# A change to a kernel

A Trainium2 kernel in Tile for eight cores. Each change is traced through the code before it is run; then its result is given, and at the end why.

## The inputs

From the reference program:

~~~python
D_MODEL = 1024
BATCH = 1
SEQ = 512
DEPTH = 1
N_FOURIER_GROUPS = 4
FOURIER_GROUP_DIM = 128
FOURIER_WIDTH = N_FOURIER_GROUPS * FOURIER_GROUP_DIM
DIL_PATTERNS = ((128, 1), (512, 4), (2048, 16))
N_DIL_GROUPS = 3
HEADS_PER_DIL_GROUP = 4
DIL_HEAD_DIM = 64
DIL_HEADS = N_DIL_GROUPS * HEADS_PER_DIL_GROUP
DIL_WIDTH = DIL_HEADS * DIL_HEAD_DIM
DIL_OUT_WIDTH = HEADS_PER_DIL_GROUP * DIL_HEAD_DIM
MEM_LEN = 256
MEM_HEADS = 4
MEM_HEAD_DIM = 128
MEM_WIDTH = MEM_HEADS * MEM_HEAD_DIM
N_BRANCHES = 3
COL_A_END = FOURIER_WIDTH
COL_B_END = COL_A_END + 3 * DIL_WIDTH
COL_C_END = COL_B_END + MEM_WIDTH
COL_TOTAL = COL_C_END + N_BRANCHES * D_MODEL
REL_BUCKETS = 32
REL_MAX_DIST = 1024
PEER_HEADS = 8
PEER_KEYS = 128
PEER_EXPERTS = PEER_KEYS * PEER_KEYS
PEER_QUERY_DIM = 128
PEER_HALF = PEER_QUERY_DIM // 2
PEER_TOPK = 16
PEER_CHUNK = 128
ALPHA = (2.0 * DEPTH) ** 0.25
BETA = (8.0 * DEPTH) ** -0.25
LN_EPS = 1e-5
NEG_INF = -1e30
_drawn_inputs = setup_float32
def setup_float32(seed: int = 0) -> dict:
    key = jax.random.key(0)
    ks = jax.random.split(key, 24)
    f32 = jnp.float32
    def nrm(k, shape, scale):
        return jax.random.normal(k, shape, f32) * scale
    return {
        "x": nrm(ks[0], (BATCH, SEQ, D_MODEL), 1.0),
        "mem": nrm(ks[1], (BATCH, MEM_LEN, D_MODEL), 1.0),
        "rel_bias": nrm(ks[2], (REL_BUCKETS, DIL_HEADS), 0.5),
        "ln0_g": 1.0 + nrm(ks[3], (D_MODEL,), 0.02),
        "ln0_b": nrm(ks[4], (D_MODEL,), 0.02),
        "w_in": nrm(ks[5], (DEPTH, D_MODEL, COL_TOTAL), D_MODEL ** -0.5),
        "b_in": nrm(ks[6], (DEPTH, COL_TOTAL), 0.02),
        "w_a": nrm(ks[7], (DEPTH, FOURIER_WIDTH, D_MODEL), FOURIER_WIDTH ** -0.5),
        "w_b": nrm(ks[8], (DEPTH, DIL_OUT_WIDTH, D_MODEL), DIL_OUT_WIDTH ** -0.5),
        "w_c": nrm(ks[9], (DEPTH, MEM_WIDTH, D_MODEL), MEM_WIDTH ** -0.5),
        "w_mem_kv": nrm(ks[10], (DEPTH, D_MODEL, 2 * MEM_WIDTH), D_MODEL ** -0.5),
        "w_o": nrm(ks[11], (DEPTH, D_MODEL, D_MODEL), BETA * D_MODEL ** -0.5),
        "ln1_g": 1.0 + nrm(ks[12], (DEPTH, D_MODEL), 0.02),
        "ln1_b": nrm(ks[13], (DEPTH, D_MODEL), 0.02),
        "w_pq": nrm(ks[14], (DEPTH, D_MODEL, PEER_HEADS * PEER_QUERY_DIM), D_MODEL ** -0.5),
        "sub_keys1": nrm(ks[15], (DEPTH, PEER_KEYS, PEER_HALF), PEER_HALF ** -0.5),
        "sub_keys2": nrm(ks[16], (DEPTH, PEER_KEYS, PEER_HALF), PEER_HALF ** -0.5),
        "u_tab": nrm(ks[17], (DEPTH, PEER_EXPERTS, D_MODEL), D_MODEL ** -0.5),
        "v_tab": nrm(ks[18], (DEPTH, PEER_EXPERTS, D_MODEL), BETA),
        "ln2_g": 1.0 + nrm(ks[19], (DEPTH, D_MODEL), 0.02),
        "ln2_b": nrm(ks[20], (DEPTH, D_MODEL), 0.02),
    }
def setup_float32(seed=0):
    import zlib
    import numpy as np
    out = dict(_drawn_inputs(seed))
    spreads = {}
    factors = {'b_in': 3.191, 'ln2_g': 2.836, 'ln2_b': 2.949}
    for name, (base, spread) in spreads.items():
        noise = np.random.default_rng([zlib.crc32(name.encode()), seed]).standard_normal(out[name].shape)
        drawn = base * np.exp(spread * noise) if base else spread * noise
        out[name] = __import__('jax').numpy.asarray(drawn.astype(out[name].dtype))
    for name, factor in factors.items():
        out[name] = (out[name] * factor).astype(out[name].dtype)
    return out
def setup_inputs():
    return {k: jnp.asarray(v).astype(jnp.bfloat16) for k, v in setup_float32(0).items()}
~~~

## The kernel

This version passes the check below. Parts that the changes do not touch are left out, as marked.

~~~python
import math
import numpy as np
import ml_dtypes
import concourse.bass as bass
import concourse.tile as tile
from concourse import mybir, masks
BF = mybir.dt.bfloat16
F32 = mybir.dt.float32
U32 = mybir.dt.uint32
AF = mybir.ActivationFunctionType
ALU = mybir.AluOpType
AX = mybir.AxisListType
P = 128
ALPHA = 2.0 ** 0.25
EPS = 1e-5
# ... lines 16 to 19 left out
def _bucket(rel):
    half, max_exact = 16, 8
# ... lines 22 to 49 left out
def _dft_seq():
# ... lines 51 to 53 left out
    for h in range(2):
        cols = tok[h * 256:(h + 1) * 256]
# ... lines 56 to 71 left out
def kernel(tc, ins, outs):
    nc = tc.nc
    out = outs[0]
    PE, DVE, ACT, POOL, SP = nc.tensor, nc.vector, nc.scalar, nc.gpsimd, nc.sync
    ohd = nc.inline_tensor(_onehot_table(), name="ohtab")
    dftd = nc.inline_tensor(_dft_seq(), name="dftseq")
    cbd = nc.inline_tensor(_const_bf(), name="constbf")
    x = ins["x"][0, :, :]
    w_in = ins["w_in"][0, :, :]
    b_in = ins["b_in"][0, :]
    pid = nc.partition_id()
    half = pid // 4
    u = pid % 4
    from contextlib import ExitStack
    es = ExitStack()
    with es:
        per = es.enter_context(tc.sbuf_pool(name="per", bufs=1))
        big = es.enter_context(tc.sbuf_pool(name="big", bufs=1))
        mid_cm = tc.sbuf_pool(name="mid", bufs=1, side="right")
        mid = mid_cm.__enter__()
        ps = es.enter_context(tc.psum_pool(name="ps", bufs=1))
# ... lines 93 to 98 stand in the diff
            return mm([P, 1024], BF, "tp", 2)
        def a2a(outap, inap, **kw):
            with tc.collective(replica_groups=GROUPS, shared_outs=[outap], sems=1) as cc:
                (recv,) = cc.sems
                inc = cc.remote_dma_broadcast_einops(outap, inap, remote_sem=recv, **kw)
# ... lines 104 to 168 stand in the diff
        def hankel(start, m):
            v = flat[bass.ds(start, m * 256)].rearrange("(t c) -> t c", c=256)[:, 0:P]
            v = v.unsqueeze(0).to_broadcast([P, m, P])
            pairs = [list(e) for e in v.ap]
            pairs[0] = [1, P]
            return bass.AP(v.tensor, v.offset, pairs)
# ... lines 175 to 192 stand in the diff
        wc = mid.tile([P, 4, 1024], BF, name="wc")
# ... lines 194 to 277 stand in the diff
            for kk in range(4):
                for m in range(2):
                    k = k2 * 4 + kk
                    PE.transpose(tp[:, kk * 256 + m * P:kk * 256 + (m + 1) * P], memt[:, m, k * P:(k + 1) * P], ident)
            ACT.copy(memT[:, k2 * 4:(k2 + 1) * 4, :].rearrange("p k c -> p (k c)"), tp[:])
# ... lines 283 to 306 left out
        def scoreB(l):
            sc = mm([P, 1024], F32, "sc", 1)
# ... lines 309 to 316 left out
            DVE.tensor_reduce(out=nm[:], in_=sc[:, 0:768], axis=AX.X, op=ALU.max, negate=True)
            pe = early.tile([P, 768], BF, name="pe", bufs=2)
            den = early.tile([P, 1], F32, name="den", bufs=2)
            ACT.activation(pe[:], sc[:, 0:768], AF.Exp, bias=nm[:], accum_out=den[:])
            rd = early.tile([P, 1], F32, name="rd", bufs=2)
# ... lines 322 to 355 stand in the diff
            cl = slice(l * P, (l + 1) * P)
            PE.matmul(scc[:, 0:256], qcT[:, cl], KcT[:, :], start=True, stop=True)
            nm = early.tile([P, 1], F32, name="nmc", bufs=2)
            DVE.tensor_reduce(out=nm[:], in_=scc[:, 0:256], axis=AX.X, op=ALU.max, negate=True)
# ... lines 360 to 369 left out
        gsend = early.tile([P, 8, 3, 64], BF, name="gsend")
        def gate(b):
            pz = proj(lambda k: wG[:, k, b, :], full, 128, 512)
            ACT.activation(gsend[:, :, b, :], pz[:].rearrange("p (s t) -> p s t", s=8), AF.Tanh, bias=bGh[:, b:b + 1], scale=0.5)
# ... lines 374 to 379 left out
        def pvB(l):
            tp = tpt()
            for m in range(6):
                PE.transpose(tp[:, m * P:(m + 1) * P], peB[l][:, m * P:(m + 1) * P], ident)
            pT = early.tile([P, 6, P], BF, name="pT", bufs=2)
            DVE.tensor_copy(out=pT[:].rearrange("p m c -> p (m c)"), in_=tp[:, 0:768])
            return pT
        def pvB2(l, pT):
            po = mm()
            for m in range(6):
                vv = V0[:, m, :] if m < 4 else V12[:, l, m - 4, :]
                PE.matmul(po[0:64, 0:P], vv, pT[:, m, :], start=(m == 0), stop=(m == 5))
            for hh in range(2):
                DVE.tensor_copy(out=osend[0:64, hh * 4 + l * 2:hh * 4 + l * 2 + 2, 2, :], in_=po[0:64, 0:P].rearrange("p (a t) -> p a t", a=2))
        def pvC(l):
            tp = tpt()
# ... lines 396 to 398 left out
            ACT.copy(pT[:].rearrange("p m c -> p (m c)"), tp[:, 0:256])
            return pT
        def pvC2(l, pT):
            po = mm()
            for m in range(2):
                PE.matmul(po[:, 0:P], Vc[:, m, :], pT[:, m, :], start=(m == 0), stop=(m == 1))
# ... lines 405 to 429 stand in the diff
        rso = early.tile([P, 1], F32, name="rso")
        rstd(rso[0:64, :], mvo[0:64, 1:2], 64)
        xor = early.tile([64, 1024], F32, name="xor")
        DVE.tensor_scalar(xor[:], xo[:], mvo[0:64, 0:1], rso[0:64, :], ALU.subtract, ALU.mult)
        pxo = mm()
        for k in range(8):
            PE.transpose(pxo[:, k * 64:(k + 1) * 64], xor[:, k * P:(k + 1) * P], identf[0:64, 0:64])
        xresT = per.tile([P, 8, 64], F32, name="xresT")
        ga0 = early.tile([P, 16], F32, name="ga0")
# ... lines 439 to 444 stand in the diff
            for k in range(8):
                PE.transpose(tp[:, k * P:(k + 1) * P], uraws[i][:, k * P:(k + 1) * P], ident)
            if i % 2 == 0:
# ... lines 448 to 462 stand in the diff
        oselb = per.tile([P, 2, 64], BF, name="oselb")
        ov = orecv[:].rearrange("p (h u) f -> p h u f", h=2)
        DVE.tensor_copy(out=osel[:].rearrange("p u b t -> p u (b t)"), in_=ov[:, bass.ds(half, 1), :, 0:128].rearrange("p h u f -> p (h u) f"))
        ovb = orecv[0:64, :, 128:192].rearrange("p (h u e) f -> p h u e f", h=2, e=2)
        for e in range(2):
            DVE.tensor_copy(out=oselb[e * 64:(e + 1) * 64, :, :], in_=ovb[:, bass.ds(half, 1), :, e, :].rearrange("p h u f -> p (h u) f"))
        msum = []
        gv = grecv[:].rearrange("p r (b t) -> p r b t", b=3)
        for b, w in enumerate((wa, wc, wb)):
            nu = 4 if b < 2 else 2
            py = mm()
# ... lines 474 to 479 left out
            msum.append(mb)
# ... lines 481 to 483 left out
        DVE.tensor_add(mT[:], msum[0][:], msum[2][:])
        pmo = mm()
# ... lines 486 to 493 stand in the diff
            return ap.unsqueeze(2).to_broadcast([P, 8, n])
        xs2 = late.tile([P, 2, 8, 64], F32, name="xs2", tag="k4")
        DVE.scalar_tensor_tensor(out=xs2[:, 0, :, :], in0=pmo[:].rearrange("p (k t) -> p k t", k=8), scalar=0.5, in1=xresT[:], op0=ALU.mult, op1=ALU.add)
        ACT.activation(xs2[:, 1, :, :], xs2[:, 0, :, :], AF.Square)
        pst = mm([P, 1024], F32, "sc", 1)
# ... lines 499 to 501 left out
        x1 = xs2[:, 0, :, :]
        mean = pst[:, 0:64]
        msq = late.tile([P, 64], F32, name="msq")
        ACT.activation(msq[:], mean, AF.Square)
        DVE.tensor_tensor(out=x1, in0=x1, in1=bk(mean, 64), op=ALU.subtract)
# ... lines 507 to 517 stand in the diff
        h1f = late.tile([P, 8, 512], BF, name="h1f")
        a2a(h1f[:], hhl[:, 0, :, :].rearrange("p k t -> p (k t)"), repeat="R p f -> S p R f")
        resf = late.tile([P, 8, 64], F32, name="resf", tag="g2", bufs=8)
        POOL.tensor_scalar_mul(resf[:], h1T[:], ALPHA)
        reshl = late.tile([P, 2, 8, 64], BF, name="reshl")
        POOL.tensor_copy(out=reshl[:, 0, :, :], in_=resf[:])
# ... lines 524 to 531 stand in the diff
                for k in range(8):
                    PE.matmul(pq[:, h * 64:(h + 1) * 64], wpq[:, k, h * P:(h + 1) * P], hhl[:, j, k, :], start=(j == 0 and k == 0), stop=(j == 1 and k == 7))
        qhi = late.tile([P, 512], BF, name="qhi")
        ACT.copy(qhi[:], pq[:])
        qlo = late.tile([P, 512], BF, name="qlo")
        DVE.tensor_tensor(out=qlo[:], in0=pq[:], in1=qhi[:], op=ALU.subtract)
# ... lines 538 to 549 left out
        late2 = es.enter_context(tc.sbuf_pool(name="late2", bufs=1, side="right", reuse_waits="tile"))
        Vt = late.tile([P, 16, 1024], BF, name="Vt")
        vr = ins["v_tab"][0, :, :].rearrange("(i j) d -> j i d", j=P)
        for i in range(4):
            SP.dma_start(out=Vt[:, i * 4:(i + 1) * 4, :], in_=vr[:, i * 4:(i + 1) * 4, :])
        act = late.tile([P, 16, 8, 64], BF, name="act")
        h1v = h1f[:].rearrange("p r (k t) -> p r k t", k=8)
        def ux(i):
            pu = mm()
# ... lines 559 to 565 stand in the diff
        for hh in range(4):
            for s in range(2):
# ... lines 568 to 570 left out
                DVE.match_replace(out=wk[:], in_to_replace=vals[:, hh, s, 0:8], in_values=sv, imm_value=-3e38)
# ... lines 572 to 580 stand in the diff
        ic = late.tile([P, 4, 16], U32, name="ic")
        for hh in range(4):
            cv = cand[:, hh, :]
# ... lines 584 to 588 left out
            DVE.max_index(out=ic[:, hh, 8:16], in_max=top[:, hh, 8:16], in_values=wk[:])
# ... lines 590 to 599 stand in the diff
        DVE.tensor_single_scalar(ab[:, 0, :], dec[:, 2, :], 5, ALU.logical_shift_right)
# ... lines 601 to 618 stand in the diff
            for hg in range(2):
                hs = slice(hg * 64, (hg + 1) * 64)
                PE.transpose(tp[hs, f * 64:(f + 1) * 64], lists[hs, f, :], ident[hs, hs])
        DVE.tensor_copy(out=lT[:].rearrange("p f t -> p (f t)"), in_=tp[:, 0:192])
        grs = [late2.tile([P, 8, 16, 16], BF, name="gr%d" % q) for q in range(4)]
        ohs = {}
        def onehots(q):
            ts = slice(q * 16, (q + 1) * 16)
            ohB = late2.tile([P, P, 16], BF, name="ohB", bufs=2)
            DVE.tensor_tensor(out=ohB[:], in0=iota16[:], in1=lT[:, 1, ts].unsqueeze(1).to_broadcast([P, P, 16]), op=ALU.is_equal)
            ohA = late2.tile([P, P, 16], BF, name="ohA", bufs=2)
            DVE.tensor_tensor(out=ohA[:], in0=iota16[:], in1=lT[:, 0, ts].unsqueeze(1).to_broadcast([P, P, 16]), op=ALU.is_equal)
            DVE.tensor_tensor(out=ohA[:], in0=ohA[:], in1=lT[:, 2, ts].unsqueeze(1).to_broadcast([P, P, 16]), op=ALU.mult)
            ohs[q] = (ohB, ohA)
        def gmat(q):
            ohB, ohA = ohs[q]
            gs = late2.tile([P, 8, 16, 16], BF, name="gs", bufs=2)
            for t4 in range(4):
                gp = mm()
                for tt in range(4):
                    t = t4 * 4 + tt
                    PE.matmul(gp[:, tt * P:(tt + 1) * P], ohB[:, :, t], ohA[:, :, t], start=True, stop=True)
                o = gs[:].rearrange("p s i t -> p t (s i)")[:, t4 * 4:(t4 + 1) * 4, :]
                ACT.copy(o, gp[:].rearrange("p (t e) -> p t e", t=4))
            a2a(grs[q][:].rearrange("p r i t -> p r (i t)"), gs[:].rearrange("p r i t -> p r (i t)"), rearrange="R p S f -> S p R f")
        gas = {}
        def gamul(q):
            gas[q] = late2.tile([P, 16, 8, 16], BF, name="ga", bufs=2)
            DVE.tensor_tensor(out=gas[q][:], in0=act[:, :, :, q * 16:(q + 1) * 16], in1=grs[q][:].rearrange("p r i t -> p i r t"), op=ALU.mult)
        onehots(0)
        gmat(0)
        ux(11)
        ux(12)
# ... lines 652 to 678 stand in the diff
        reds = {}
        def reduce1(q):
            pr = mm([P, 1024], F32, "sc", 1)
            acc = pr[:, 0:128]
# ... lines 683 to 692 left out
        def reduce2(q):
            pr, x2, xr2 = reds[q]
            st = pr[:, 512:544]
            PE.matmul(st, onesf[:, :], xr2[:].rearrange("p s t -> p (s t)"), start=True, stop=True)
            x2c = x2[:, 0, :, :]
            msq = late.tile([P, 16], F32, name="msq2", bufs=2)
            ACT.activation(msq[:], st[:, 0:16], AF.Square)
            DVE.tensor_tensor(out=x2c, in0=x2c, in1=bk(st[:, 0:16], 16), op=ALU.subtract)
# ... lines 701 to 719 stand in the diff
        def outp(q):
            for r in range(4):
                for a in range(2):
# ... lines 723 to 739 stand in the diff
        ogather(3)
        outp(3)
~~~

## The check

Each version is built for the chip and then run in the instruction-level simulator with its race detector on. The run must end, and the outputs must be finite and agree with the reference within bounds. A version can fail by a data race, a semaphore race, a deadlock, NaN or inf, wrong values, a read of memory that it has not written, or a refusal by the build. The simulator fills memory that was never written with NaN and refuses most reads of bytes that still belong to an earlier tile. Tile gives a tile its slot at its first write; tiles of one tag take their slots in the order in which the code first writes them, while other ready work may be reordered; a deadlock over slots is found when the kernel is built. The race detector takes semaphore waits and drains, with what follows from them, as order. Queue order serves between TensorE's matmuls and transposes, except in the row-tile case below; on another engine it does not order a compute instruction's write after an earlier compute instruction's read, whatever the distance. It also counts as data races, when nothing orders them, two engines on one PSUM bank and 32-partition quadrant, reads included; two matmuls from different row tiles of one tiling mode into one bank and quadrant; and two Pool instructions in which different Q7 cores both read or both write the same 16 partitions, the cores being counted from each operand's start partition. A wait on an engine's compute instruction covers its earlier compute instructions. Most reads of SBUF or PSUM bytes last written under another tensor's name are refused, padding included.

## Change 1, to the kernel above

~~~diff
--- before.py
+++ after.py
@@ -93,6 +93,7 @@
         dram = es.enter_context(tc.tile_pool(name="dram", bufs=1, space=bass.MemoryType.DRAM))
         early_cm = tc.sbuf_pool(name="early", bufs=1)
         early = early_cm.__enter__()
+        es.enter_context(tc.manual_schedule())
         def mm(shape=(P, 512), dt=F32, name="mm", bufs=4):
             return ps.tile(list(shape), dt, name=name, tag=name, bufs=bufs)
         def tpt():
@@ -104,65 +105,122 @@
                 cc.wait_inc(recv, inc, acquire=[outap])
         xr = x.rearrange("(i r) d -> r i d", r=4)
         xt = [early.tile([P, 1024], BF, name="xt%d" % r) for r in range(4)]
-        for r in range(2):
+        for r in range(4):
             SP.dma_start(out=xt[r][:], in_=xr[r, :, :])
         cb = per.tile([P, 640], BF, name="cb")
-        SP.dma_start(out=cb[:], in_=cbd[:, :])
-        for r in range(2, 4):
-            SP.dma_start(out=xt[r][:], in_=xr[r, :, :])
+        oht = early.tile([33, 9 * 256], BF, name="oht", tag="s1")
+        ACT.dma_start(out=cb[:], in_=cbd[:, :])
+        ACT.dma_start(out=oht[:], in_=ohd[:, :])
         ident = cb[:, 0:128]
         iota = cb[:, 128:256]
         dc = cb[:, 256:512]
         anti = cb[:, 512:640]
-        rw = early.tile([64, P], BF, name="rw")
+        rw = early.tile([32, P], BF, name="rw")
+        rw2 = early.tile([32, P], BF, name="rw2")
         relb = early.tile([33, 3], BF, name="relb")
+        mhalf = per.tile([P, 1], F32, name="mhalf")
+        ones1 = per.tile([1, P], BF, name="ones1")
+        onesf = per.tile([P, P], F32, name="onesf")
+        keys = per.tile([P, 2, P], BF, name="keys")
         POOL.memset(rw[:], 0.0)
         POOL.memset(relb[:], 1.0)
+        POOL.memset(mhalf[:], -0.5)
         with nc.allow_non_contiguous_dma(reason="small bias columns"):
             POOL.dma_start(out=relb[0:32, :], in_=ins["rel_bias"][:, :].rearrange("b (g j) -> b g j", g=3)[:, :, bass.ds(u, 1)].rearrange("b g j -> b (g j)"))
         POOL.dma_start(out=rw[0:8, :], in_=ins["ln0_g"][:].rearrange("(k p) -> k p", p=P))
         POOL.dma_start(out=rw[8:16, :], in_=ins["ln0_b"][:].rearrange("(k p) -> k p", p=P))
-        POOL.dma_start(out=rw[53:62, 0:64], in_=b_in[512:2816].rearrange("(g j c) -> g j c", g=9, j=4)[:, bass.ds(u, 1), :].rearrange("g j c -> (g j) c"))
-        POOL.dma_start(out=rw[48:49, :], in_=b_in[0:512].rearrange("(g c) -> g c", g=4)[bass.ds(u, 1), :])
-        POOL.dma_start(out=rw[49:50, :], in_=b_in[2816:3328].rearrange("(g c) -> g c", g=4)[bass.ds(u, 1), :])
-        POOL.dma_start(out=rw[50:53, :], in_=b_in[3328:6400].rearrange("(b s c) -> b s c", b=3, s=8)[:, bass.ds(pid, 1), :].rearrange("b s c -> (b s) c"))
-        bV = early.tile([1, 192], BF, name="bV")
-        POOL.dma_start(out=bV[:].rearrange("o (g c) -> o g c", g=3), in_=b_in[2048:2816].rearrange("(o g j c) -> o g j c", o=1, g=3, j=4)[:, :, bass.ds(u, 1), :].rearrange("o g j c -> o g (j c)"))
-        POOL.dma_start(out=rw[16:24, :], in_=ins["ln1_g"][0, :].rearrange("(k p) -> k p", p=P))
-        POOL.dma_start(out=rw[24:32, :], in_=ins["ln1_b"][0, :].rearrange("(k p) -> k p", p=P))
-        POOL.dma_start(out=rw[32:40, :], in_=ins["ln2_g"][0, :].rearrange("(k p) -> k p", p=P))
-        POOL.dma_start(out=rw[40:48, :], in_=ins["ln2_b"][0, :].rearrange("(k p) -> k p", p=P))
-        oht = early.tile([33, 9 * 256], BF, name="oht", tag="s1")
-        ACT.dma_start(out=oht[:], in_=ohd[:, :])
+        POOL.dma_start(out=rw[16:17, :], in_=b_in[0:512].rearrange("(g c) -> g c", g=4)[bass.ds(u, 1), :])
+        POOL.dma_start(out=rw[17:18, :], in_=b_in[2816:3328].rearrange("(g c) -> g c", g=4)[bass.ds(u, 1), :])
+        POOL.dma_start(out=rw[18:21, :], in_=b_in[3328:6400].rearrange("(b s c) -> b s c", b=3, s=8)[:, bass.ds(pid, 1), :].rearrange("b s c -> (b s) c"))
+        POOL.dma_start(out=rw[21:30, 0:64], in_=b_in[512:2816].rearrange("(g j c) -> g j c", g=9, j=4)[:, bass.ds(u, 1), :].rearrange("g j c -> (g j) c"))
         memt = early.tile([P, 2, 1024], BF, name="memt")
         SP.dma_start(out=memt[:], in_=ins["mem"][0, :, :].rearrange("(m p) d -> p m d", p=P))
-        wkv = early.tile([P, 8, 2, P], BF, name="wkv")
-        wkv_src = ins["w_mem_kv"][0, :, :].rearrange("(k p) (s g c) -> p k s g c", p=P, s=2, g=4)
-        for s in range(2):
-            SP.dma_start(out=wkv[:, :, s, :], in_=wkv_src[:, :, s, bass.ds(u, 1), :].rearrange("p k g c -> p k (g c)"))
         wB = early.tile([P, 8, 9, 64], BF, name="wB")
         w_in_k = w_in.rearrange("(k p) c -> k p c", p=P)
         for k in range(8):
             src = w_in_k[k, :, 512:2816].rearrange("p (g j c) -> p g j c", g=9, j=4)[:, :, bass.ds(u, 1), :]
             SP.dma_start(out=wB[:, k, :, :], in_=src.rearrange("p g j c -> p g (j c)"))
+        wA = early.tile([P, 8, P], BF, name="wA")
+        SP.dma_start(out=wA[:], in_=w_in[:, 0:512].rearrange("(k p) (g c) -> p k g c", p=P, g=4)[:, :, bass.ds(u, 1), :].rearrange("p k g c -> p k (g c)"))
+        wkv = early.tile([P, 8, 2, P], BF, name="wkv")
+        wkv_src = ins["w_mem_kv"][0, :, :].rearrange("(k p) (s g c) -> p k s g c", p=P, s=2, g=4)
+        for s in range(2):
+            SP.dma_start(out=wkv[:, :, s, :], in_=wkv_src[:, :, s, bass.ds(u, 1), :].rearrange("p k g c -> p k (g c)"))
+        wC = early.tile([P, 8, P], BF, name="wC")
+        SP.dma_start(out=wC[:], in_=w_in[:, 2816:3328].rearrange("(k p) (g c) -> p k g c", p=P, g=4)[:, :, bass.ds(u, 1), :].rearrange("p k g c -> p k (g c)"))
+        def rstd(dst, ve, n=P):
+            POOL.tensor_tensor(out=dst, in0=ve, in1=mhalf[0:n, :], op=ALU.pow)
+        def bn(src, n, name):
+            st = early.tile([P, 2, 6], F32, name=name + "st", bufs=2)
+            for c in range(2):
+                DVE.bn_stats(st[0:n, c, :], src[:, c * 512:(c + 1) * 512])
+            mv = early.tile([P, 2], F32, name=name + "mv", bufs=2)
+            DVE.bn_aggr(mv[0:n, :], st[0:n, :, :].rearrange("p a b -> p (a b)"))
+            DVE.tensor_scalar_add(mv[0:n, 1:2], mv[0:n, 1:2], EPS)
+            return mv
+        acc = early.tile([P, 4], F32, name="acc")
+        junk = early.tile([P, 1024], BF, name="junk")
+        rsx = [early.tile([P, 1], F32, name="rsx%d" % r) for r in range(4)]
+        bank = [mm([P, 1024], BF, "mm", 4) for _ in range(4)]
         btab = early.tile([1, 9 * 256], BF, name="btab")
-        for c in range(5):
-            n0, n1 = c * 512, min((c + 1) * 512, 9 * 256)
-            pb = mm()
-            for (a, b, g) in ((0, 1792, 0), (1792, 2048, 1), (2048, 2304, 2)):
-                lo, hi = max(a, n0), min(b, n1)
-                if lo < hi:
-                    PE.matmul(pb[0:1, lo - n0:hi - n0], relb[:, g:g + 1], oht[:, lo:hi], start=True, stop=True)
-            if c % 2 == 0:
-                ACT.copy(btab[:, n0:n1], pb[0:1, 0:n1 - n0])
+        def astats(j, r):
+            ACT.activation(junk[:], xt[r][:], AF.Identity, accum_out=acc[:, 2 * j:2 * j + 1])
+            ACT.activation(junk[:], xt[r][:], AF.Square, accum_out=acc[:, 2 * j + 1:2 * j + 2])
+        def table(n0, n1):
+            pb = mm([P, 1024], F32, "sc", 1)
+            for c0 in range(n0, n1, 512):
+                for (a, b, g) in ((0, 1792, 0), (1792, 2048, 1), (2048, 2304, 2)):
+                    lo, hi = max(a, c0), min(b, min(c0 + 512, n1))
+                    if lo < hi:
+                        PE.matmul(pb[0:1, lo - n0:hi - n0], relb[:, g:g + 1], oht[:, lo:hi], start=True, stop=True)
+            ACT.copy(btab[:, n0:n1], pb[0:1, 0:n1 - n0])
+        def norm(r, mean):
+            DVE.tensor_scalar(xt[r][:], xt[r][:], mean, rsx[r][:], ALU.subtract, ALU.mult)
+            for k in range(8):
+                PE.transpose(bank[k // 2][:, (k % 2) * 512 + r * P:(k % 2) * 512 + (r + 1) * P], xt[r][:, k * P:(k + 1) * P], ident)
+        mean13 = {}
+        def mstats(j, r):
+            mean13[r] = early.tile([P, 1], F32, name="mean%d" % r)
+            DVE.tensor_scalar_mul(mean13[r][:], acc[:, 2 * j:2 * j + 1], 1.0 / 1024.0)
+            msq = early.tile([P, 1], F32, name="msq%d" % r)
+            DVE.tensor_scalar(msq[:], mean13[r][:], mean13[r][:], EPS, ALU.mult, ALU.subtract)
+            vv = early.tile([P, 1], F32, name="vv%d" % r)
+            DVE.scalar_tensor_tensor(out=vv[:], in0=acc[:, 2 * j + 1:2 * j + 2], scalar=1.0 / 1024.0, in1=msq[:], op0=ALU.mult, op1=ALU.subtract)
+            rstd(rsx[r][:], vv[:])
+        mv0 = bn(xt[0], P, "l0")
+        rstd(rsx[0][:], mv0[:, 1:2])
+        astats(0, 1)
+        table(0, 1024)
+        mv2 = bn(xt[2], P, "l0")
+        rstd(rsx[2][:], mv2[:, 1:2])
+        norm(0, mv0[:, 0:1])
+        astats(1, 3)
+        mstats(0, 1)
+        norm(2, mv2[:, 0:1])
+        norm(1, mean13[1][:])
+        mstats(1, 3)
+        norm(3, mean13[3][:])
+        pt = tpt()
+        PE.transpose(pt[:, 0:32], rw[:, :], ident[0:32, 0:32])
+        cols = per.tile([P, 32], F32, name="cols")
+        ACT.copy(cols[:], pt[:, 0:32])
+        h0T = early.tile([P, 8, 512], BF, name="h0T")
+        for k in range(8):
+            src = bank[k // 2][:, (k % 2) * 512:(k % 2 + 1) * 512]
+            if k // 2 % 2 == 0:
+                ACT.activation(h0T[:, k, :], src, AF.Identity, bias=cols[:, 8 + k:9 + k], scale=cols[:, k:k + 1])
             else:
-                DVE.tensor_copy(out=btab[:, n0:n1], in_=pb[0:1, 0:n1 - n0])
+                DVE.tensor_scalar(h0T[:, k, :], src, cols[:, k:k + 1], cols[:, 8 + k:9 + k], ALU.mult, ALU.add)
+        hQ = early.tile([P, 8, 256], BF, name="hQ")
+        DVE.tensor_copy(out=hQ[:], in_=h0T[:].rearrange("p k (h c) -> p k h c", h=2)[:, :, bass.ds(half, 1), :].rearrange("p k h c -> p k (h c)"))
+        bAf, bCf = cols[:, 16:17], cols[:, 17:18]
+        bBf = cols[:, 21:30]
+        table(1024, 2048)
+        table(2048, 2304)
         bscr = dram.tile([1, 9 * 256], BF, name="bscr")
         SP.dma_start(out=bscr[:, :], in_=btab[:])
-        wA = early.tile([P, 8, P], BF, name="wA")
-        SP.dma_start(out=wA[:], in_=w_in[:, 0:512].rearrange("(k p) (g c) -> p k g c", p=P, g=4)[:, :, bass.ds(u, 1), :].rearrange("p k g c -> p k (g c)"))
-        wC = early.tile([P, 8, P], BF, name="wC")
-        SP.dma_start(out=wC[:], in_=w_in[:, 2816:3328].rearrange("(k p) (g c) -> p k g c", p=P, g=4)[:, :, bass.ds(u, 1), :].rearrange("p k g c -> p k (g c)"))
+        dft = early.tile([P, 4, 2, 256], BF, name="dft")
+        SP.dma_start(out=dft[:].rearrange("p r s c -> p (r s c)"), in_=dftd[bass.ds(half, 1), :, :].rearrange("o p f -> p (o f)"))
         flat = bscr[:, :].rearrange("a b -> (a b)")
         B0 = early.tile([P, 2, 4, P], BF, name="B0")
         B12 = early.tile([P, 2, P], BF, name="B12")
@@ -175,18 +233,16 @@
         for l in range(2):
             SP.dma_start(out=B0[:, l, :, :], in_=hankel((3 - l - 2 * half) * 256, 4))
         SP.dma_start(out=B12[:], in_=hankel(7 * 256, 2))
-        dft = early.tile([P, 4, 2, 256], BF, name="dft")
-        SP.dma_start(out=dft[:].rearrange("p r s c -> p (r s c)"), in_=dftd[bass.ds(half, 1), :, :].rearrange("o p f -> p (o f)"))
+        wG = early.tile([P, 8, 3, P], BF, name="wG")
+        for b in range(3):
+            SP.dma_start(out=wG[:, :, b, :], in_=w_in[:, 3328 + b * 1024:3328 + (b + 1) * 1024].rearrange("(k p) (s c) -> p k s c", p=P, s=8)[:, :, bass.ds(pid, 1), :].rearrange("p k s c -> p k (s c)"))
         xo = early.tile([64, 1024], BF, name="xo")
         xs = x.rearrange("(a i r) d -> r a i d", a=2, r=4)
         SP.dma_start(out=xo[:], in_=xs[bass.ds(pid // 2, 1), bass.ds(pid % 2, 1), :, :].rearrange("r a i d -> (r a i) d"))
-        wG = early.tile([P, 8, 3, P], BF, name="wG")
-        for b in range(3):
-            SP.dma_start(out=wG[:, :, b, :], in_=w_in[:, 3328 + b * 1024:3328 + (b + 1) * 1024].rearrange("(k p) (s c) -> p k s c", p=P, s=8)[:, :, bass.ds(pid, 1), :].rearrange("p k s c -> p k (s c)"))
         ur = ins["u_tab"][0, :, :].rearrange("(i j) d -> i j d", j=P)
         uraws = {}
         def uload(i):
-            uraws[i] = per.tile([P, 1024], BF, name="uraw", bufs=4)
+            uraws[i] = per.tile([P, 1024], BF, name="uraw", bufs=6)
             SP.dma_start(out=uraws[i][:], in_=ur[i, :, :])
         wa = mid.tile([P, 4, 1024], BF, name="wa")
         SP.dma_start(out=wa[:], in_=ins["w_a"][0, :, :].rearrange("(k p) d -> p k d", p=P))
@@ -194,84 +250,27 @@
         SP.dma_start(out=wc[:], in_=ins["w_c"][0, :, :].rearrange("(k p) d -> p k d", p=P))
         wb = mid.tile([P, 2, 1024], BF, name="wb")
         SP.dma_start(out=wb[:], in_=ins["w_b"][0, :, :].rearrange("(k p) d -> p k d", p=P))
-        keys = per.tile([P, 2, P], BF, name="keys")
+        wo = mid.tile([P, 8, 1024], BF, name="wo")
+        SP.dma_start(out=wo[:], in_=ins["w_o"][0, :, :].rearrange("(k p) d -> p k d", p=P))
         POOL.memset(keys[:], 0.0)
         SP.dma_start(out=keys[:, 0, 0:64], in_=ins["sub_keys1"][0, :, :])
         SP.dma_start(out=keys[:, 1, 64:128], in_=ins["sub_keys2"][0, :, :])
-        for i in range(4):
+        for i in range(6):
             uload(i)
-        wo = mid.tile([P, 8, 1024], BF, name="wo")
-        SP.dma_start(out=wo[:], in_=ins["w_o"][0, :, :].rearrange("(k p) d -> p k d", p=P))
         wpq = mid.tile([P, 8, 1024], BF, name="wpq")
         SP.dma_start(out=wpq[:], in_=ins["w_pq"][0, :, :].rearrange("(k p) d -> p k d", p=P))
-        ones1 = per.tile([1, P], BF, name="ones1")
+        bV = early.tile([1, 192], BF, name="bV")
+        POOL.dma_start(out=bV[:].rearrange("o (g c) -> o g c", g=3), in_=b_in[2048:2816].rearrange("(o g j c) -> o g j c", o=1, g=3, j=4)[:, :, bass.ds(u, 1), :].rearrange("o g j c -> o g (j c)"))
+        bGh = early.tile([P, 3], F32, name="bGh")
         POOL.memset(ones1[:], 1.0)
-        onesf = per.tile([P, P], F32, name="onesf")
         POOL.memset(onesf[:], 1.0 / 1024.0)
+        POOL.dma_start(out=rw2[0:8, :], in_=ins["ln1_g"][0, :].rearrange("(k p) -> k p", p=P))
+        POOL.dma_start(out=rw2[8:16, :], in_=ins["ln1_b"][0, :].rearrange("(k p) -> k p", p=P))
+        POOL.dma_start(out=rw2[16:24, :], in_=ins["ln2_g"][0, :].rearrange("(k p) -> k p", p=P))
+        POOL.dma_start(out=rw2[24:32, :], in_=ins["ln2_b"][0, :].rearrange("(k p) -> k p", p=P))
         osend = early.tile([P, 8, 3, 64], BF, name="osend")
         POOL.memset(osend[:], 0.0)
-        cols = per.tile([P, 64], F32, name="cols")
-        mhalf = per.tile([P, 64], F32, name="mhalf")
-        POOL.memset(mhalf[:], -0.5)
-        def rstd(dst, ve, n=P, w=1):
-            POOL.tensor_tensor(out=dst, in0=ve, in1=mhalf[0:n, 0:w], op=ALU.pow)
-        h0T = early.tile([P, 8, 512], BF, name="h0T")
-        mean4 = early.tile([P, 4], F32, name="mean4")
-        var4 = early.tile([P, 4], F32, name="var4")
-        rs4 = early.tile([P, 4], F32, name="rs4")
-        acc = early.tile([P, 4], F32, name="acc")
-        junk = early.tile([P, 1024], BF, name="junk")
-        m2 = early.tile([P, 2], F32, name="m2")
-        def bn(src, n, name):
-            st = early.tile([P, 2, 6], F32, name=name + "st", bufs=2)
-            for c in range(2):
-                DVE.bn_stats(st[0:n, c, :], src[:, c * 512:(c + 1) * 512])
-            mv = early.tile([P, 2], F32, name=name + "mv", bufs=2)
-            DVE.bn_aggr(mv[0:n, :], st[0:n, :, :].rearrange("p a b -> p (a b)"))
-            DVE.tensor_scalar_add(mv[0:n, 1:2], mv[0:n, 1:2], EPS)
-            return mv
-        bank = [mm([P, 1024], BF, "mm", 4) for _ in range(4)]
-        for j, r in enumerate((1, 3)):
-            ACT.activation(junk[:], xt[r][:], AF.Identity, accum_out=acc[:, 2 * j:2 * j + 1])
-            ACT.activation(junk[:], xt[r][:], AF.Square, accum_out=acc[:, 2 * j + 1:2 * j + 2])
-        rsx = [early.tile([P, 1], F32, name="rsx%d" % r) for r in range(4)]
-        def norm(r, mean):
-            DVE.tensor_scalar(xt[r][:], xt[r][:], mean, rsx[r][:], ALU.subtract, ALU.mult)
-            for k in range(8):
-                PE.transpose(bank[k // 2][:, (k % 2) * 512 + r * P:(k % 2) * 512 + (r + 1) * P], xt[r][:, k * P:(k + 1) * P], ident)
-        mvs = {}
-        for r in (0, 2):
-            mvs[r] = bn(xt[r], P, "l0")
-            rstd(rsx[r][:], mvs[r][:, 1:2])
-        mean13 = {}
-        for j, r in enumerate((1, 3)):
-            mean13[r] = early.tile([P, 1], F32, name="mean%d" % r)
-            DVE.tensor_scalar_mul(mean13[r][:], acc[:, 2 * j:2 * j + 1], 1.0 / 1024.0)
-            msq = early.tile([P, 1], F32, name="msq%d" % r)
-            DVE.tensor_scalar(msq[:], mean13[r][:], mean13[r][:], EPS, ALU.mult, ALU.subtract)
-            vv = early.tile([P, 1], F32, name="vv%d" % r)
-            DVE.scalar_tensor_tensor(out=vv[:], in0=acc[:, 2 * j + 1:2 * j + 2], scalar=1.0 / 1024.0, in1=msq[:], op0=ALU.mult, op1=ALU.subtract)
-            rstd(rsx[r][:], vv[:])
-            if r == 1:
-                norm(0, mvs[0][:, 0:1])
-                norm(2, mvs[2][:, 0:1])
-                norm(1, mean13[1][:])
-        norm(3, mean13[3][:])
-        pt = tpt()
-        PE.transpose(pt[:, 0:64], rw[:, :], ident[0:64, 0:64])
-        ACT.copy(cols[:], pt[:, 0:64])
-        for k in range(8):
-            src = bank[k // 2][:, (k % 2) * 512:(k % 2 + 1) * 512]
-            if k % 2 == 0:
-                ACT.activation(h0T[:, k, :], src, AF.Identity, bias=cols[:, 8 + k:9 + k], scale=cols[:, k:k + 1])
-            else:
-                DVE.tensor_scalar(h0T[:, k, :], src, cols[:, k:k + 1], cols[:, 8 + k:9 + k], ALU.mult, ALU.add)
-        hQ = early.tile([P, 8, 256], BF, name="hQ")
-        DVE.tensor_copy(out=hQ[:], in_=h0T[:].rearrange("p k (h c) -> p k h c", h=2)[:, :, bass.ds(half, 1), :].rearrange("p k h c -> p k (h c)"))
-        bAf, bCf = cols[:, 48:49], cols[:, 49:50]
-        bBf = cols[:, 53:62]
-        bGh = early.tile([P, 3], F32, name="bGh")
-        POOL.tensor_scalar_mul(bGh[:], cols[:, 50:53], 0.5)
+        POOL.tensor_scalar_mul(bGh[:], cols[:, 18:21], 0.5)
         memT = early.tile([P, 8, 256], BF, name="memT", tag="s1")
         for k2 in range(2):
             tp = tpt()
@@ -322,34 +321,34 @@
             DVE.reciprocal(rd[:], den[:])
             DVE.tensor_scalar_mul(pe[:], pe[:], rd[:])
             return pe
+        V0 = early.tile([P, 4, 64], BF, name="V0")
+        V12 = early.tile([P, 2, 2, 64], BF, name="V12")
+        Vc = early.tile([P, 2, P], BF, name="Vc")
+        KcT = early.tile([P, 256], BF, name="KcT")
+        qcT = early.tile([P, 256], BF, name="qcT")
         peB = [scoreB(0)]
-        KcT = early.tile([P, 256], BF, name="KcT")
         pk = proj(lambda k: wkv[:, k, 0, :], lambda k: memT[:, k, :], 128, 256)
-        DVE.tensor_copy(out=KcT[:], in_=pk[:, 0:256])
-        qcT = early.tile([P, 256], BF, name="qcT")
+        ACT.copy(KcT[:], pk[:, 0:256])
         pz = proj(lambda k: wC[:, k, :], own, 128, 256)
         ACT.activation(qcT[:], pz[:, 0:256], AF.Identity, bias=bCf)
-        peB.append(scoreB(1))
-        V0 = early.tile([P, 4, 64], BF, name="V0")
         pv = mm()
         for r in range(4):
             for k in range(8):
                 PE.matmul(pv[:, r * 64:(r + 1) * 64], h0T[:, k, r * P:(r + 1) * P], wBf[:, k, 384:448], start=(k == 0), stop=False)
             PE.matmul(pv[:, r * 64:(r + 1) * 64], ones1[:, :], bV[:, 0:64], start=False, stop=True)
-        ACT.copy(V0[:].rearrange("p r c -> p (r c)"), pv[:, 0:256])
-        V12 = early.tile([P, 2, 2, 64], BF, name="V12")
+        DVE.tensor_copy(out=V0[:].rearrange("p r c -> p (r c)"), in_=pv[:, 0:256])
+        peB.append(scoreB(1))
         pv = mm()
         for l in range(2):
             for k in range(8):
                 PE.matmul(pv[:, l * P:(l + 1) * P], hQ[:, k, l * P:(l + 1) * P], wBf[:, k, 448:576], start=(k == 0), stop=False)
             PE.matmul(pv[:, l * P:(l + 1) * P], ones1[:, :], bV[:, 64:192], start=False, stop=True)
-        ACT.copy(V12[:].rearrange("p l g c -> p (l g c)"), pv[:, 0:256])
-        Vc = early.tile([P, 2, P], BF, name="Vc")
+        DVE.tensor_copy(out=V12[:].rearrange("p l g c -> p (l g c)"), in_=pv[:, 0:256])
         pk = mm()
         for m in range(2):
             for k in range(8):
                 PE.matmul(pk[:, m * P:(m + 1) * P], memT[:, k, m * P:(m + 1) * P], wkv[:, k, 1, :], start=(k == 0), stop=(k == 7))
-        DVE.tensor_copy(out=Vc[:].rearrange("p m c -> p (m c)"), in_=pk[:, 0:256])
+        ACT.copy(Vc[:].rearrange("p m c -> p (m c)"), pk[:, 0:256])
         cscale = 128.0 ** -0.5
         def scoreC(l):
             scc = mm()
@@ -405,25 +404,21 @@
             for hh in range(2):
                 ACT.copy(osend[:, hh * 4 + l * 2:hh * 4 + l * 2 + 2, 1, :], po[:, 0:P].rearrange("p (a t) -> p a t", a=2))
         pTB = [pvB(0)]
-        gate(0)
-        pTB.append(pvB(1))
         pTC = [pvC(0), pvC(1)]
         pvB2(0, pTB[0])
-        gate(1)
-        pvB2(1, pTB[1])
-        pvC2(0, pTC[0])
-        pvC2(1, pTC[1])
+        pTB.append(pvB(1))
         po = mm()
         for r in range(4):
             for s in range(2):
                 PE.matmul(po[:, 0:256], PQ[:, r, s * P:(s + 1) * P], dft[:, r, s, :], start=(r == 0 and s == 0), stop=(r == 3 and s == 1))
+        pvC2(0, pTC[0])
+        pvC2(1, pTC[1])
         ACT.copy(osend[:, 0:4, 0, :], po[:, 0:256].rearrange("p (a t) -> p a t", a=4))
-        DVE.tensor_copy(out=osend[:, 4:8, 0, :], in_=po[:, 0:256].rearrange("p (a t) -> p a t", a=4))
-        gate(2)
+        ACT.copy(osend[:, 4:8, 0, :], po[:, 0:256].rearrange("p (a t) -> p a t", a=4))
+        pvB2(1, pTB[1])
         orecv = per.tile([P, 8, 192], BF, name="orecv")
         grecv = per.tile([P, 8, 192], BF, name="grecv")
         a2a(orecv[:], osend[:].rearrange("p s b t -> p s (b t)"), rearrange="R p S f -> S p R f")
-        a2a(grecv[:], gsend[:].rearrange("p s b t -> p s (b t)"), rearrange="R p S f -> S p R f")
         identf = per.tile([P, P], F32, name="identf")
         DVE.tensor_copy(out=identf[:], in_=ident)
         mvo = bn(xo, 64, "lo")
@@ -439,6 +434,9 @@
         DVE.tensor_scalar_mul(ga0[:], cols[:, 0:16], ALPHA)
         DVE.tensor_tensor(out=xresT[:], in0=pxo[:].rearrange("p (k t) -> p k t", k=8), in1=ga0[:, 0:8].unsqueeze(2).to_broadcast([P, 8, 64]), op=ALU.mult)
         DVE.tensor_tensor(out=xresT[:], in0=xresT[:], in1=ga0[:, 8:16].unsqueeze(2).to_broadcast([P, 8, 64]), op=ALU.add)
+        for b in range(3):
+            gate(b)
+        a2a(grecv[:], gsend[:].rearrange("p s b t -> p s (b t)"), rearrange="R p S f -> S p R f")
         UT = big.tile([P, 16, 8, P], BF, name="UT")
         def utrans(i):
             tp = tpt()
@@ -448,15 +446,16 @@
                 ACT.copy(UT[:, i, :, :].rearrange("p k c -> p (k c)"), tp[:])
             else:
                 DVE.tensor_copy(out=UT[:, i, :, :].rearrange("p k c -> p (k c)"), in_=tp[:])
-            if i + 4 < 16:
-                uload(i + 4)
-        for i in range(6):
-            utrans(i)
+            if i + 6 < 16:
+                uload(i + 6)
         tp = tpt()
         KBD = per.tile([P, 256], BF, name="KBD")
         for s in range(2):
             PE.transpose(tp[:, s * P:(s + 1) * P], keys[:, s, :], ident)
+        PE.transpose(tp[:, 256:288], rw2[:, :], ident[0:32, 0:32])
         DVE.tensor_copy(out=KBD[:], in_=tp[:, 0:256])
+        c2 = per.tile([P, 32], F32, name="c2")
+        DVE.tensor_copy(out=c2[:], in_=tp[:, 256:288])
         early_cm.__exit__(None, None, None)
         late = es.enter_context(tc.sbuf_pool(name="late", bufs=1, reuse_waits="tile"))
         osel = per.tile([P, 4, 2, 64], BF, name="osel")
@@ -486,8 +485,6 @@
         for ko in range(8):
             for k in range(8):
                 PE.matmul(pmo[:, ko * 64:(ko + 1) * 64], wo[:, k, ko * P:(ko + 1) * P], mT[:, k, :], start=(k == 0), stop=(k == 7))
-        for i in range(6, 16):
-            utrans(i)
         def bk(ap, n):
             return ap.unsqueeze(1).to_broadcast([P, 8, n])
         def bt(ap, n):
@@ -507,11 +504,14 @@
         var = late.tile([P, 64], F32, name="var")
         DVE.scalar_tensor_tensor(out=var[:], in0=pst[:, 512:576], scalar=EPS, in1=msq[:], op0=ALU.add, op1=ALU.subtract)
         rs = late.tile([P, 64], F32, name="rs")
-        rstd(rs[:], var[:], w=64)
-        DVE.tensor_tensor(out=x1, in0=x1, in1=bt(cols[:, 16:24], 64), op=ALU.mult)
+        ACT.activation(rs[:], var[:], AF.Sqrt)
+        for i in range(10):
+            utrans(i)
+        DVE.tensor_tensor(out=x1, in0=x1, in1=bt(c2[:, 0:8], 64), op=ALU.mult)
         h1T = late.tile([P, 8, 64], F32, name="h1T", tag="g2", bufs=8)
+        DVE.reciprocal(rs[:], rs[:])
         DVE.tensor_tensor(out=h1T[:], in0=x1, in1=bk(rs[:], 64), op=ALU.mult)
-        DVE.tensor_tensor(out=h1T[:], in0=h1T[:], in1=bt(cols[:, 24:32], 64), op=ALU.add)
+        DVE.tensor_tensor(out=h1T[:], in0=h1T[:], in1=bt(c2[:, 8:16], 64), op=ALU.add)
         hhl = late.tile([P, 2, 8, 64], BF, name="hhl")
         ACT.copy(hhl[:, 0, :, :], h1T[:])
         DVE.tensor_tensor(out=hhl[:, 1, :, :], in0=h1T[:], in1=hhl[:, 0, :, :], op=ALU.subtract)
@@ -524,8 +524,8 @@
         POOL.tensor_tensor(out=reshl[:, 1, :, :], in0=resf[:], in1=reshl[:, 0, :, :], op=ALU.subtract)
         iota16 = late.tile([P, P, 16], BF, name="iota16", tag="k4")
         POOL.tensor_copy(out=iota16[:], in_=iota.unsqueeze(2).to_broadcast([P, P, 16]))
-        etile = late.tile([P, 4, 16], F32, name="etile")
-        POOL.memset(etile[:], math.e)
+        iota64 = late.tile([P, 16, 64], BF, name="iota64")
+        POOL.tensor_copy(out=iota64[:], in_=iota[:, 0:16].unsqueeze(2).to_broadcast([P, 16, 64]))
         pq = mm()
         for h in range(8):
             for j in range(2):
@@ -559,7 +559,9 @@
             for k in range(8):
                 PE.matmul(pu[:].rearrange("p (r t) -> p r t", r=8), UT[:, i, k, :], h1v[:, :, k, :], start=(k == 0), stop=(k == 7))
             ACT.activation(act[:, i, :, :].rearrange("p r t -> p (r t)"), pu[:], AF.Gelu)
-        for i in range(11):
+        for i in range(10, 16):
+            utrans(i)
+        for i in range(7):
             ux(i)
         vals = late.tile([P, 4, 2, 16], F32, name="vals")
         idx = late.tile([P, 4, 2, 16], U32, name="idx")
@@ -572,9 +574,9 @@
                 DVE.max(out=vals[:, hh, s, 8:16], in_=wk[:])
                 DVE.max_index(out=idx[:, hh, s, 0:8], in_max=vals[:, hh, s, 0:8], in_values=sv)
                 DVE.max_index(out=idx[:, hh, s, 8:16], in_max=vals[:, hh, s, 8:16], in_values=wk[:])
-        idf = late.tile([P, 4, 2, 16], BF, name="idf")
-        DVE.tensor_copy(out=idf[:], in_=idx[:])
-        cand = late.tile([P, 4, 80], F32, name="cand")
+        idf = late.tile([P, 2, 16, 4], BF, name="idf")
+        DVE.tensor_copy(out=idf[:], in_=idx[:].rearrange("p h s a -> p s a h"))
+        cand = late2.tile([P, 4, 80], F32, name="cand")
         for (p0, a0, na, nb) in ((0, 0, 2, 16), (32, 2, 2, 8), (48, 4, 4, 4), (64, 8, 8, 2)):
             DVE.tensor_tensor(out=cand[:, :, p0:p0 + na * nb].rearrange("p h (a b) -> p h a b", a=na), in0=vals[:, :, 0, a0:a0 + na].unsqueeze(3).to_broadcast([P, 4, na, nb]), in1=vals[:, :, 1, 0:nb].unsqueeze(2).to_broadcast([P, 4, na, nb]), op=ALU.add)
         top = late.tile([P, 4, 16], F32, name="top")
@@ -590,10 +592,12 @@
         lists = late.tile([P, 3, 64], BF, name="lists")
         ex = late.tile([P, 4, 16], F32, name="ex")
         POOL.tensor_tensor(out=ex[:], in0=top[:], in1=top[:, :, 0:1].to_broadcast([P, 4, 16]), op=ALU.subtract)
-        POOL.tensor_tensor(out=ex[:], in0=etile[:], in1=ex[:], op=ALU.pow)
+        ACT.activation(ex[:], ex[:], AF.Exp)
+        for i in range(7, 11):
+            ux(i)
         icf = ic[:].rearrange("p h k -> p (h k)")
-        dec = late.tile([P, 4, 64], U32, name="dec")
-        ab = late.tile([P, 2, 64], U32, name="ab")
+        dec = late2.tile([P, 4, 64], U32, name="dec")
+        ab = late2.tile([P, 2, 64], U32, name="ab")
         DVE.tensor_single_scalar(dec[:, 0, :], icf, 4, ALU.logical_shift_right)
         DVE.tensor_scalar(dec[:, 1, :], icf, 15, 16, ALU.bitwise_and, ALU.bitwise_or)
         DVE.tensor_tensor(out=dec[:, 2, :], in0=dec[:, 1, :], in1=dec[:, 0, :], op=ALU.logical_shift_left)
@@ -601,18 +605,19 @@
         DVE.tensor_single_scalar(dec[:, 3, :], dec[:, 2, :], 31, ALU.bitwise_and)
         DVE.tensor_tensor(out=dec[:, 1, :], in0=dec[:, 3, :], in1=dec[:, 0, :], op=ALU.logical_shift_right)
         DVE.tensor_single_scalar(ab[:, 1, :], dec[:, 1, :], 15, ALU.bitwise_and)
-        abf = late.tile([P, 2, 64], BF, name="abf")
-        DVE.tensor_copy(out=abf[:], in_=ab[:])
+        abf = late.tile([P, 2, 16, 4], BF, name="abf")
+        DVE.tensor_copy(out=abf[:], in_=ab[:].rearrange("p s (h k) -> p s k h", h=4))
         for s in range(2):
             oh = late.tile([P, 16, 64], BF, name="oh", tag="g2", bufs=8)
-            DVE.tensor_tensor(out=oh[:], in0=abf[:, s, :].unsqueeze(1).to_broadcast([P, 16, 64]), in1=iota16[:].rearrange("p j t -> p (j t)")[:, 0:256].rearrange("p (j t) -> p j t", t=16)[:, :, 0:1].to_broadcast([P, 16, 64]), op=ALU.is_equal)
-            DVE.tensor_tensor(out=oh[:].rearrange("p a (h k) -> p a h k", h=4), in0=oh[:].rearrange("p a (h k) -> p a h k", h=4), in1=idf[:, :, s, :].rearrange("p h a -> p a h").unsqueeze(3).to_broadcast([P, 16, 4, 16]), op=ALU.mult)
-            with nc.allow_low_precision(reason="exact small integers"):
-                DVE.tensor_reduce(out=lists[:, s, :], in_=oh[:].rearrange("p a t -> p t a"), axis=AX.X, op=ALU.add)
+            DVE.tensor_tensor(out=oh[:], in0=abf[:, s, :, :].rearrange("p k h -> p (k h)").unsqueeze(1).to_broadcast([P, 16, 64]), in1=iota64[:], op=ALU.is_equal)
+            DVE.tensor_tensor(out=oh[:].rearrange("p a (k h) -> p a k h", h=4), in0=oh[:].rearrange("p a (k h) -> p a k h", h=4), in1=idf[:, s, :, :].unsqueeze(2).to_broadcast([P, 16, 16, 4]), op=ALU.mult)
+            for w in (8, 4, 2):
+                DVE.tensor_tensor(out=oh[:, 0:w, :], in0=oh[:, 0:w, :], in1=oh[:, w:2 * w, :], op=ALU.add)
+            DVE.tensor_tensor(out=lists[:, s, :], in0=oh[:, 0, :], in1=oh[:, 1, :], op=ALU.add)
         sm = late.tile([P, 4], F32, name="sm")
         DVE.reduce_sum(out=sm[:], in_=ex[:], axis=AX.X)
         DVE.reciprocal(sm[:], sm[:])
-        DVE.tensor_tensor(out=lists[:, 2, :].rearrange("p (h k) -> p h k", h=4), in0=ex[:], in1=sm[:].unsqueeze(2).to_broadcast([P, 4, 16]), op=ALU.mult)
+        DVE.tensor_tensor(out=lists[:, 2, :].rearrange("p (k h) -> p h k", h=4), in0=ex[:], in1=sm[:].unsqueeze(2).to_broadcast([P, 4, 16]), op=ALU.mult)
         lT = late.tile([P, 3, 64], BF, name="lT")
         tp = tpt()
         for f in range(3):
@@ -652,27 +657,27 @@
         onehots(1)
         gmat(1)
         ux(13)
+        onehots(2)
+        gamul(0)
+        gmat(2)
         ux(14)
-        onehots(2)
-        gmat(2)
         ux(15)
         onehots(3)
         gmat(3)
-        yss, yrs, o2s, oalls = {}, {}, {}, {}
+        yss, yrs, o2s, oalls, pys = {}, {}, {}, {}, {}
         def vpart(q, d0):
-            py = mm()
-            for d in range(4):
+            if d0 % 4 == 0:
+                pys[q] = mm()
+            py = pys[q]
+            for d in range(d0 % 4, d0 % 4 + 2):
                 for i in range(16):
-                    PE.matmul(py[:, d * P:(d + 1) * P], Vt[:, i, (d0 + d) * P:(d0 + d + 1) * P], gas[q][:, i, :, :].rearrange("p r t -> p (r t)"), start=(i == 0), stop=(i == 15))
+                    PE.matmul(py[:, d * P:(d + 1) * P], Vt[:, i, (d0 // 4 * 4 + d) * P:(d0 // 4 * 4 + d + 1) * P], gas[q][:, i, :, :].rearrange("p r t -> p (r t)"), start=(i == 0), stop=(i == 15))
             if d0 == 0:
                 yss[q] = late.tile([P, 8, 8, 16], BF, name="ys", tag="g2", bufs=8)
-            o = yss[q][:, :, d0:d0 + 4, :].rearrange("p s d t -> p d s t")
-            v = py[:].rearrange("p (d s t) -> p d s t", d=4, s=8)
-            if d0 == 0:
-                ACT.copy(o, v)
-            else:
-                for z in range(2):
-                    (ACT.copy if z else DVE.tensor_copy)(o[:, 2 * z:2 * z + 2], v[:, 2 * z:2 * z + 2])
+            if d0 % 4 == 2:
+                o = yss[q][:, :, d0 - 2:d0 + 2, :].rearrange("p s d t -> p d s t")
+                v = py[:].rearrange("p (d s t) -> p d s t", d=4, s=8)
+                (ACT.copy if d0 == 2 else DVE.tensor_copy)(o, v)
         def ysend(q):
             yrs[q] = late.tile([P, 8, 128], BF, name="yr", tag="g2", bufs=8)
             a2a(yrs[q][:], yss[q][:].rearrange("p s d t -> p s (d t)"), rearrange="R p S f -> S p R f")
@@ -701,19 +706,20 @@
             var = late.tile([P, 16], F32, name="var2", bufs=2)
             DVE.scalar_tensor_tensor(out=var[:], in0=st[:, 16:32], scalar=EPS, in1=msq[:], op0=ALU.add, op1=ALU.subtract)
             rs = late.tile([P, 16], F32, name="rs2", bufs=2)
-            rstd(rs[:], var[:], w=16)
-            DVE.tensor_tensor(out=x2c, in0=x2c, in1=bt(cols[:, 32:40], 16), op=ALU.mult)
+            ACT.activation(rs[:], var[:], AF.Sqrt)
+            DVE.tensor_tensor(out=x2c, in0=x2c, in1=bt(c2[:, 16:24], 16), op=ALU.mult)
+            DVE.reciprocal(rs[:], rs[:])
             DVE.tensor_tensor(out=x2c, in0=x2c, in1=bk(rs[:], 16), op=ALU.mult)
             o2 = late.tile([P, 8, 16], BF, name="o2", bufs=2)
-            DVE.tensor_tensor(out=o2[:], in0=x2c, in1=bt(cols[:, 40:48], 16), op=ALU.add)
+            DVE.tensor_tensor(out=o2[:], in0=x2c, in1=bt(c2[:, 24:32], 16), op=ALU.add)
             o2s[q] = o2
         def ogather(q):
-            tp = tpt()
-            for d in range(8):
-                PE.transpose(tp[0:16, d * P:(d + 1) * P], o2s[q][:, d, :], ident)
             orow = late.tile([16, 1024], BF, name="orow", tag="g2", bufs=8)
-            ACT.copy(orow[:, 0:512], tp[0:16, 0:512])
-            DVE.tensor_copy(out=orow[:, 512:1024], in_=tp[0:16, 512:1024])
+            for z in range(2):
+                tp = tpt()
+                for d in range(4):
+                    PE.transpose(tp[0:16, d * P:(d + 1) * P], o2s[q][:, z * 4 + d, :], ident)
+                (ACT.copy if z else DVE.tensor_copy)(orow[:, z * 512:(z + 1) * 512], tp[0:16, 0:512])
             oalls[q] = late.tile([P, 1024], BF, name="oall", tag="g2", bufs=8)
             a2a(oalls[q][:], orow[:], repeat="R t f -> S (R t) f")
         dst = out[0, :, :].rearrange("(a i r) d -> r a i d", a=2, r=4)
@@ -723,17 +729,22 @@
                     R = r * 2 + a
                     (SP if a == 0 else ACT).dma_start(out=dst[r, a, q * 16:(q + 1) * 16, :], in_=oalls[q][R * 16:(R + 1) * 16, :])
         for q in range(4):
-            gamul(q)
+            if q:
+                gamul(q)
             vpart(q, 0)
+            if q > 1:
+                ogather(q - 2)
+            vpart(q, 2)
+            vpart(q, 4)
             if q > 0:
                 reduce1(q - 1)
-            if q > 1:
-                outp(q - 2)
-            vpart(q, 4)
+            vpart(q, 6)
             ysend(q)
             if q > 0:
                 reduce2(q - 1)
-                ogather(q - 1)
+            if q > 1:
+                outp(q - 2)
+        ogather(2)
         outp(2)
         reduce1(3)
         reduce2(3)
~~~

### Trace

1. Hunks in diff order.
   - `tc.manual_schedule()` entered; each engine's work now follows code order.
   - Prologue: `xt`, `cb`, `oht` loads moved; `rw` split into `rw` [32,128] and `rw2` [32,128]; `mhalf` now [P,1]; statistics, bias table and norms interleaved; the table moves to PSUM tag `sc`; `h0T` evacuation is split by bank; `cols` is 32 wide.
   - Loads: `dft`, `wG`, `wo`, `bV` moved; `uraw` goes from 4 to 6 slots.
   - Scores and values: copies change engine; `scoreB(1)` moves after `V0`.
   - PV phase reordered; gates come after the `orecv` exchange; `c2` is transposed from `rw2`.
   - Norm 1: `ACT.activation(rs, var, Sqrt)` plus `DVE.reciprocal`; `utrans` regrouped 0–9 and 10–15.
   - Routing: `iota64`; `idf`, `abf`, `lists` reordered (k,h); `cand`, `dec`, `ab` move to `late2`; Exp on ACT; `ux` split 0–6 and 7–10.
   - Expert part: `gamul(0)` and `onehots(2)`, `gmat(2)` moved up; `vpart` in halves; `ogather` in two `tp` tiles and later.

2. Prologue PSUM. `mm` has 4 one-bank slots, `tp` 2, `sc` one slot of two banks: 8 banks. The four `bank` tiles hold every `mm` slot until the `h0T` copies. Does anything between need `mm`? `table` takes `sc`, and `pt = tpt()` takes `tp`. No slot cycle there. `table(1024,2048)` writes 0–512, then 512–768 and 768–1024, so no matmul crosses a bank. `table(2048,2304)` writes 0–256.

3. Bias columns. `rw` rows 0–7 ln0_g, 8–15 ln0_b, 16 A, 17 C, 18–20 gates, 21–29 B. Readers: `cols[:, 16:17]`, `17:18`, `18:21`, `21:30`. They agree. `rw2` rows 0–31 are all loaded, and `PE.transpose(tp[:, 256:288], rw2[:, :], ident[0:32, 0:32])` gives ln1_g at 0–7, ln1_b 8–15, ln2_g 16–23, ln2_b 24–31. The readers `c2[:, 0:8]`, `8:16`, `16:24`, `24:32` match, and the copy into `c2` precedes the exit of `early`.

4. `rstd` lost its width argument. The printed calls are the `rsx` columns and `rso[0:64, :]`, all one column wide, and `mhalf[0:n, :]` is one column written by the early memset. The two wide calls became Sqrt then reciprocal: `rs` is written by ACT, inverted by DVE, then multiplied into `x1`. That order is in the code.

5. `uraw`: `uload(0..5)` fill six slots. `utrans(0)` transposes slot 0 and then loads 6; `utrans(9)` loads 15; `utrans(10..15)` load nothing. All are read after their load. `UT` is complete before `ux(0)`, since `for i in range(10, 16): utrans(i)` precedes it.

6. PV phase under code order. `mm` tiles: `pvB2(0)`, the Fourier `po`, `pvC2(0)`, `pvC2(1)`, then `pvB2(1)`, which needs the first one's slot, already copied out. `pvB`'s `pT` has two slots. The tile name in `pvC` is in lines left out, so whether it shares that tag stays open.

7. Space. `late2`: `gr` 16384, `ohB` 8192, `ohA` 8192, `gs` 8192, `ga` 8192, `cand` 1280, `dec` 1024, `ab` 512 = 51968 bytes, below the 53248 of `mid`. `late` gains `iota64` 2048 and loses `etile` 256 and the moved 2816. `per` gains about 3.8 KiB. The full total cannot be formed, because lines are left out.

8. Routing layout. `idf` is [P, s, a, h] and `abf` [P, s, k, h], so `oh`'s last axis is k·4+h. The multiplication by `idf[:, s, :, :].unsqueeze(2)` puts h innermost. `lists[:, 2, :]` is written through `"p (k h) -> p h k"`. All three lists agree. The halving adds fold 16 to 8, 4, 2, then 1; the in-place sums write `oh[:, 0:w]` and read the same addresses as `in0`, with `in1` disjoint. Index values stay below 128, exact in BF.

9. Expert part, who writes `act`. `ux(i)` ends with `ACT.activation(act[:, i, :, :]...)`, one i per call, and this is the only printed writer. `gamul(q)` computes `in0=act[:, :, :, q * 16:(q + 1) * 16]`, that is, all 16 values of i, into `ga` [P,16,8,16]. The calls in the new order are:
   - `ux(0..6)`, `ux(7..10)`
   - `onehots(0)`, `gmat(0)`, `ux(11)`, `ux(12)`
   - `onehots(1)`, `gmat(1)`, `ux(13)`
   - `onehots(2)`, `gamul(0)`, `gmat(2)`
   - `ux(14)`, `ux(15)`, `onehots(3)`, `gmat(3)`

   Are planes 14 and 15 written when `gamul(0)` reads them? At that point i = 0..13 have been written. The writes of 14 and 15 are traced later, so they become writes after the read. Tile orders by code position, so it holds those writes behind the DVE read and never puts them in front of it. Before the change, `gamul(0)` stood in the loop after `ux(15)`.

10. Could planes 14 and 15 hold something legal? `act = late.tile([P, 16, 8, 64], ...)` has one buffer and no memset. `late` opens after `early` is left and takes over its space. The bytes of planes 14 and 15 (2 × 1024 per partition) are therefore either never written or last written under an `early` tile's name. Both are an illegal read. In the NaN case, `ga[:, 14:16]` would enter `vpart(0, 0)` through i = 14, 15 and spread to every row of quarter 0. The read itself comes before that spread.

11. `gamul` for q = 1..3 runs in the loop, after `ux(15)`, and reads complete planes. Only the hoisted call is wrong. `ga` has two slots; `gamul(2)` follows all of `vpart(0, ·)`, so no slot cycle.

12. `vpart` halves: d0 = 0, 2, 4, 6 give weight columns 0–1, 2–3, 4–5, 6–7. Each d closes its own accumulation before the next starts, so clearing the bank's written bits, which the Trainium skill's PSUM page describes for a first matmul, harms no open group. The copy at d0 = 2 and 6 covers four d.

13. Tail: `ogather(0)` runs at q = 2 after `reduce2(0)` at q = 1; `ogather(1)` at q = 3; `o2` slot 0 is read before `reduce2(2)` rewrites it. Printed `g2` order: `h1T`, `resf`, two `oh`, `ys0`, `yr0`, `ys1`, `yr1`, `orow0`, `oall0`, `ys2`, `yr2`, and so on. Each ninth tile finds its predecessor's readers earlier in the code (`oall2` follows `outp(0)`). No deadlock is visible in the printed lines.

14. Weighing. The `gamul(0)` read of `act` planes 14 and 15 before `ux(14)` and `ux(15)` is certain on every schedule, since dependencies fix the read ahead of the writes. It is not a race, because that order is enforced. The `pvC` tag and the space total are only open points in unseen lines. The forecast is a refused read of memory that its own tile has not yet written; NaN would only be the consequence were the bytes untouched.

Verdict before the run: it reads memory that it has not written, or goes out of bounds (chance of passing: 3 in 100).

### Result

The version read memory that it had not written, or went out of bounds.

~~~text
concourse.bass_interp.WorkerFailure: Worker process crashed during simulation: 1 (exit code 1), 3 (exit code 1), 4 (exit code 1)
Worker 1 raised RuntimeError: Attempt to read data for sbuf tensor act_1212 (id: 143) accessed memory that's potentially conflicting with
- pT_574 (line 383, id: 93)
- pT_602 (line 383, id: 96)
~~~

## Trying a fix

Steps 9 and 10 found it: the message names `act_1212` conflicting with `pT_574` and `pT_602`, both from line 383, `pvB`'s `pT`, an `early` tile. Planes 14 and 15 are unwritten at `gamul(0)`. The call must follow `ux(15)`; no other call reads unwritten planes.

~~~diff
--- before.py
+++ after.py
@@ -659,9 +659,9 @@
         ux(13)
         onehots(2)
-        gamul(0)
         gmat(2)
         ux(14)
         ux(15)
         onehots(3)
+        gamul(0)
         gmat(3)
         yss, yrs, o2s, oalls, pys = {}, {}, {}, {}, {}
~~~

All 16 planes of `act` are written before `gamul(0)` reads them, and it still precedes the loop and `gmat(3)`. Tile counts and pool sizes do not change, `ga` keeps two slots, and every producer of its inputs stands earlier, so no slot cycle arises. The risk is a second fault in the expert part or the reordered tail, which the crash kept from running, or values off after the new Sqrt steps. Chance of passing: 85 in 100.

The patched version passed the check.

The pass confirms that the early `gamul(0)` was the fault. The patch cures it, since all 16 planes of `act` are written before the read; the patched version was not run on a chip. It gives up the hoist above `gmat(2)`, `ux(14)`, `ux(15)` and `onehots(3)`; the call still precedes `gmat(3)` and the loop. The printed lines show no second place to mend, and no other hunk was tested alone.

## Why change 1 failed

The deciding rule, from the check, is that most reads of bytes last written under another tensor's name are refused, this one included, and Tile takes dependencies from code order, so it cannot put a later write in front of the read. Before the change `gamul(0)` stood in the loop, behind `ux(15)`.

A chip would be harmed too: by the code, quarter 0 would multiply leftover bytes into `ga`, and `vpart(0, ...)` would sum i = 14 and 15 into its result (not run).

The trace in hindsight. The forecast was right. Step 9 decided it by listing the calls and finding planes 0 to 13 written; step 10 left two cases, "either never written or last written under an `early` tile's name", and the message points to the second on worker 1, the only crashed worker whose message is printed.

Step 13's "Printed `g2` order: ... `yr1`, `orow0`, `oall0`, `ys2`" holds: `vpart(2, 0)` makes the `tile()` call for the psum tile and for `ys2` before `ogather(0)`, but `ys2` is first written in `vpart(2, 2)`, after `orow0` and `oall0`, and a slot is given at the first write.

Step 6 left the `pvC` tag open and step 7 the space total, both resting on left-out lines. The patched version's pass settles space, slot deadlock and the new routing layout for the simulator.

To carry over. When a call that reads a whole tile is hoisted among calls that each write one plane of it, count the planes written before its new place in code order, because Tile orders the later writes after the read.
